# A change to a kernel

A Trainium2 kernel in Tile for eight cores. Each change is traced through the code before it is run; then its result is given, and at the end why.

## The inputs

From the reference program:

~~~python
D_MODEL = 1024
BATCH = 1
SEQ = 256
DEPTH = 2
HEAD_DIM = 64
ROPE_THETA = 10000.0
NORM_EPS = 1e-6
Q_BLOCK = 128
MLA_HEADS = 6
MLA_Q_RANK = 384
MLA_KV_RANK = 256
MLA_NOPE_DIM = 64
MLA_ROPE_DIM = 32
MLA_V_DIM = 64
SWA_HEADS = 6
SWA_KV_HEADS = 2
WINDOW = 128
DIFF_HEADS = 4
DIFF_QK_DIM = 32
DIFF_V_DIM = 64
MIX_WIDTH = MLA_HEADS * MLA_V_DIM + SWA_HEADS * HEAD_DIM + DIFF_HEADS * DIFF_V_DIM
IN_SPLITS = (
    MLA_Q_RANK, MLA_KV_RANK, MLA_ROPE_DIM,
    SWA_HEADS * HEAD_DIM, SWA_KV_HEADS * HEAD_DIM, SWA_KV_HEADS * HEAD_DIM,
    DIFF_HEADS * 2 * DIFF_QK_DIM, DIFF_HEADS * 2 * DIFF_QK_DIM, DIFF_HEADS * DIFF_V_DIM,
)
IN_WIDTH = sum(IN_SPLITS)
N_GROUPS = 4
EXPERTS_PER_GROUP = 8
TOP_K = 2
EXPERT_FF = 256
kernel_name = "hymba_style_mla_swa_diff_hmoe_encoder"
_drawn_inputs = setup_float32
def setup_float32(seed: int = 0) -> dict:
    key = jax.random.key(0)
    ks = jax.random.split(key, 32)
    def nrm(k, shape, scale):
        return jax.random.normal(k, shape, jnp.float32) * scale
    def gain(k, shape):
        return 1.0 + 0.02 * jax.random.normal(k, shape, jnp.float32)
    L, D, E, G, F = DEPTH, D_MODEL, EXPERTS_PER_GROUP, N_GROUPS, EXPERT_FF
    return {
        "x": nrm(ks[0], (BATCH, SEQ, D), 1.0),
        "attn_norm": gain(ks[1], (L, D)),
        "w_in": nrm(ks[2], (L, D, IN_WIDTH), D ** -0.5),
        "mla_q_norm": gain(ks[3], (L, MLA_Q_RANK)),
        "mla_kv_norm": gain(ks[4], (L, MLA_KV_RANK)),
        "mla_w_uq": nrm(ks[5], (L, MLA_Q_RANK, MLA_HEADS * (MLA_NOPE_DIM + MLA_ROPE_DIM)), MLA_Q_RANK ** -0.5),
        "mla_w_ukv": nrm(ks[6], (L, MLA_KV_RANK, MLA_HEADS * (MLA_NOPE_DIM + MLA_V_DIM)), MLA_KV_RANK ** -0.5),
        "swa_sink": nrm(ks[7], (L, SWA_HEADS), 0.5),
        "diff_lq1": nrm(ks[8], (L, DIFF_QK_DIM), 0.1),
        "diff_lk1": nrm(ks[9], (L, DIFF_QK_DIM), 0.1),
        "diff_lq2": nrm(ks[10], (L, DIFF_QK_DIM), 0.1),
        "diff_lk2": nrm(ks[11], (L, DIFF_QK_DIM), 0.1),
        "diff_subln": gain(ks[12], (L, DIFF_V_DIM)),
        "w_out": nrm(ks[13], (L, MIX_WIDTH, D), MIX_WIDTH ** -0.5),
        "ffn_norm": gain(ks[14], (L, D)),
        "router_group": nrm(ks[15], (L, D, G), D ** -0.5),
        "router_group_bias": nrm(ks[16], (L, G), 0.01),
        "router_expert": nrm(ks[17], (L, D, G * E), D ** -0.5),
        "router_expert_bias": nrm(ks[18], (L, G * E), 0.01),
        "w_gate": nrm(ks[19], (L, G, E, D, F), D ** -0.5),
        "w_up": nrm(ks[20], (L, G, E, D, F), D ** -0.5),
        "w_down": nrm(ks[21], (L, G, E, F, D), F ** -0.5),
        "final_norm": gain(ks[22], (D,)),
    }
def setup_float32(seed=0):
    import zlib
    import numpy as np
    out = dict(_drawn_inputs(seed))
    spreads = {}
    factors = {'mla_q_norm': 7.172,
     'mla_kv_norm': 5.093,
     'swa_sink': 63.103,
     'router_group_bias': 10.818,
     'final_norm': 22.618,
     'diff_subln': 3.912,
     'router_expert_bias': 3.796}
    for name, (base, spread) in spreads.items():
        noise = np.random.default_rng([zlib.crc32(name.encode()), seed]).standard_normal(out[name].shape)
        drawn = base * np.exp(spread * noise) if base else spread * noise
        out[name] = __import__('jax').numpy.asarray(drawn.astype(out[name].dtype))
    for name, factor in factors.items():
        out[name] = (out[name] * factor).astype(out[name].dtype)
    return out
def setup_inputs():
    return {k: jnp.asarray(v).astype(jnp.bfloat16) for k, v in setup_float32(0).items()}
~~~

## The kernel

This version passes the check below. Parts that the changes do not touch are left out, as marked.

~~~python
import math
import numpy as np
import ml_dtypes
import concourse.bass as bass
from concourse import mybir
BF = mybir.dt.bfloat16
HF = mybir.dt.float16
F32 = mybir.dt.float32
I32 = mybir.dt.int32
ACT = mybir.ActivationFunctionType
ALU = mybir.AluOpType
AX = mybir.AxisListType
EPS = 1e-6
NEG = -1e30
G8 = [list(range(8))]
WIDTHS = (96, 128, 256)
K_LO = [384, 512, 1056, 1184, 1568, 1696, 1824, 1952]
Q_LO = [0, 128, 256, 672, 736, 800, 1312, 1440]
Q_HI = [Q_LO[i] + (192 if 3 <= i < 6 else 64) for i in range(8)]
def input_shard_spec():
    e = ("core_a", "core_b", "hbm")
    return {
        "mla_w_uq": (None, None, "core_a"),
        "mla_w_ukv": (None, None, "core_a"),
        "w_out": (None, None, e),
        "router_expert": (None, None, ("core_a", "core_b")),
        "router_expert_bias": (None, ("core_a", "core_b")),
        "w_gate": (None, ("core_a", "core_b"), "hbm", None, None),
        "w_up": (None, ("core_a", "core_b"), "hbm", None, None),
        "w_down": (None, ("core_a", "core_b"), "hbm", None, None),
    }
def _cossin(dim):
    inv = 1.0 / (10000.0 ** (np.arange(0, dim, 2, dtype=np.float32) / dim))
    ang = np.arange(256, dtype=np.float32)[:, None] * inv[None, :]
    return np.cos(ang).T, np.sin(ang).T
def _rope_rows(n, dim):
    C, S, R = np.ones((n, 256), np.float32), np.zeros((n, 256), np.float32), np.zeros((n, n), np.float32)
# ... lines 38 to 49 left out
    def __init__(self):
        self.n, self.at, self.parts = 0, {}, []
# ... lines 52 to 64 left out
    def array(self):
        return np.concatenate(self.parts, axis=2)
def _tables():
# ... lines 68 to 91 left out
    for nm, tab in (("Cq", C96), ("Sq", S96)):
# ... lines 93 to 114 left out
    sm, dm = np.zeros((8, 128, 1)), np.zeros((8, 128, 2))
# ... lines 116 to 126 left out
        for t, lo, h in ((1, 64, 0), (2, 0, 1), (2, 64, 2)):
# ... lines 128 to 142 left out
    t2.add("iota1", np.tile(np.arange(1, 257)[None], (128, 1)), HF)
    t2.add("iotap", np.arange(1, 129)[:, None] + np.array([[0, 128]]), F32)
    return t0, t1, t2
def kernel(tc, ins, outs):
# ... lines 147 to 150 left out
    d_o = nc.inline_tensor(offs.astype(np.int32), name="tab_o")
    SP = nc.sync
    V_, A_, G_, PE = nc.vector, nc.scalar, nc.gpsimd, nc.tensor
    ET = mybir.EngineType
    with tc.sbuf_pool(name="cst", bufs=1) as cst, tc.sbuf_pool(name="wk", bufs=1) as wk, tc.psum_pool(
        name="ps", bufs=7
    ) as pp, tc.psum_pool(name="psw", bufs=1) as pw_, tc.manual_schedule(engines={ET.PE, ET.Activation, ET.DVE, ET.SP}):
        def T(shape, dt, name):
            return cst.tile(shape, dt, name=name, tag=name)
        def W(shape, dt, name, bufs=1):
            return wk.tile(shape, dt, name=name, tag=name, bufs=bufs)
        def P():
            return pp.tile([128, 512], F32, name="ps", tag="ps")
        A_.preload_act_table_set("natural_log_exp_and_others")
        x_tok = T([128, 2, 8, 128], BF, "x_tok")
        SP.dma_start(out=x_tok[:], in_=ins["x"][0].rearrange("(t p) (k d) -> p t k d", p=128, k=8))
        stg = T([60, 128], BF, "stg")
        stgA = T([16, 128], BF, "stgA")
        A_.dma_start(out=stgA[:], in_=ins["attn_norm"].rearrange("l (k p) -> (l k) p", p=128))
        tt = [T([128, t.n], mybir.dt.uint16, f"tt{i}") for i, t in enumerate(tabs)]
        def load_tab(i):
            if i == 0:
                SP.dma_start(out=tt[0][:], in_=d_t[0][0, :, :])
                return
            SP.dma_start(out=tt[i][:], in_=d_t[i][bass.ds(pid, 1), :, :].rearrange("o p f -> (o p) f"))
        def c(name, rows=128):
            for t, tl in zip(tabs, tt):
                if name in t.at:
                    a, b, dt = t.at[name]
                    return tl[:rows, a:b].bitcast(dt)
            raise KeyError(name)
        load_tab(0)
        pid = SP.partition_id()
        pid_g = G_.partition_id()
        ko_ = SP.value_load(d_o[bass.ds(pid, 1), 0:1], min_val=0, max_val=1952)
        ql_ = G_.value_load(d_o[bass.ds(pid_g, 1), 1:2], min_val=0, max_val=1440)
        qh_ = G_.value_load(d_o[bass.ds(pid_g, 1), 2:3], min_val=0, max_val=1504)
        wkq = [T([128, 8, 256], BF, f"wkq{l}") for l in range(2)]
        wkr = [T([128, 8, 96], BF, f"wkr{l}") for l in range(2)]
        uqr = [T([128, 3, 288], BF, f"uqr{l}") for l in range(2)]
        ukvr = [T([128, 2, 384], BF, f"ukvr{l}") for l in range(2)]
        wo = [T([128, 2, 4, 128], BF, f"wo{l}") for l in range(2)]
        wg = T([128, 4, 8, 256], BF, "wg")
        wu = T([128, 4, 8, 256], BF, "wu")
        wd = T([128, 4, 2, 1024], BF, "wd")
        for l in range(2):
            V_.memset(wkr[l][:, :, 0:64], 0.0)
        def gate(t, src):
            V_.tensor_copy(out=t, in_=src)
        def load_k(l):
            wv = ins["w_in"][l].rearrange("(k p) c -> p k c", p=128)
            SP.dma_start(out=wkq[l][:, :, 0:128], in_=wv[:, :, bass.ds(ko_, 128)])
        def load_kr(l, eng):
            wv = ins["w_in"][l].rearrange("(k p) c -> p k c", p=128)
            eng.dma_start(out=wkr[l][:, :, 64:96], in_=wv[:, :, 640:672])
        def load_q(l):
            wv = ins["w_in"][l].rearrange("(k p) c -> p k c", p=128)
            G_.dma_start(out=wkq[l][:, :, 128:192], in_=wv[:, :, bass.ds(ql_, 64)])
            G_.dma_start(out=wkq[l][:, :, 192:256], in_=wv[:, :, bass.ds(qh_, 64)])
        def load_mla(l):
            SP.dma_start(out=uqr[l][:], in_=ins["mla_w_uq"][l].rearrange("(k p) c -> p k c", p=128))
            SP.dma_start(out=ukvr[l][:], in_=ins["mla_w_ukv"][l].rearrange("(k p) c -> p k c", p=128))
        def load_out(l):
            src, w = ins["w_out"][l], wo[l]
            m = src[0:384].rearrange("(a r) c -> r a c", a=2)
            s = src[384:768].rearrange("(a r) c -> r a c", a=2)
            d = src[768:1024].rearrange("(h a r) c -> h r a c", h=2, a=2)
            SP.dma_start(out=w[:, :, 0, :], in_=m[0:128])
            SP.dma_start(out=w[0:64, :, 1, :], in_=m[128:192])
            SP.dma_start(out=w[64:128, :, 1, :], in_=s[0:64])
            SP.dma_start(out=w[:, :, 2, :], in_=s[64:192])
            SP.dma_start(out=w[0:64, :, 3, :], in_=d[0])
            SP.dma_start(out=w[64:128, :, 3, :], in_=d[1])
        def load_gu(l, e, which):
            w, nm = (wg, "w_gate") if which == 0 else (wu, "w_up")
            SP.dma_start(out=w[:, e], in_=ins[nm][l, 0, e].rearrange("(k p) f -> p k f", p=128))
        def load_down(l, e):
            SP.dma_start(out=wd[:, e], in_=ins["w_down"][l, 0, e].rearrange("(k p) f -> p k f", p=128))
        load_k(0)
        load_q(0)
        for r, nm, n in ((40, "mla_q_norm", 6), (46, "mla_kv_norm", 4), (16, "ffn_norm", 16)):
            A_.dma_start(out=stg[r : r + n, :], in_=ins[nm].rearrange("l (k p) -> (l k) p", p=128))
        A_.dma_start(out=stg[0:16, :], in_=ins["attn_norm"].rearrange("l (k p) -> (l k) p", p=128))
        A_.dma_start(out=stg[32:40, :], in_=ins["final_norm"].rearrange("(k p) -> k p", p=128))
        load_tab(1)
        load_kr(0, SP)
        load_mla(0)
        x_mine = T([128, 2, 128], BF, "x_mine")
        SP.dma_start(
            out=x_mine[:], in_=ins["x"][0].rearrange("(t p) d -> p t d", p=128)[:, :, bass.ds(pid * 128, 128)]
        )
        load_tab(2)
        stgS = T([2, 128], BF, "stgS")
        for j in range(2):
            G_.dma_start(out=stgS[:, j * 64 : j * 64 + 64], in_=ins["diff_subln"][:, :])
        snk = T([128, 12], BF, "snk")
        G_.dma_start(out=snk[:], in_=ins["swa_sink"][:, :].flatten().partition_broadcast(128))
        lq = T([128, 4, 64], BF, "lq")
        for j, nm in enumerate(("diff_lq1", "diff_lk1", "diff_lq2", "diff_lk2")):
            G_.dma_start(out=lq[:, j, :], in_=ins[nm][:, :].flatten().partition_broadcast(128))
        rb = T([128, 24], BF, "rb")
        G_.dma_start(out=rb[:, 0:8], in_=ins["router_group_bias"][:, :].flatten().partition_broadcast(128))
        G_.dma_start(out=rb[:, 8:24], in_=ins["router_expert_bias"][:, :].flatten().partition_broadcast(128))
        wr = T([128, 2, 8, 12], BF, "wr")
        def load_router():
            for l in range(2):
                SP.dma_start(out=wr[:, l, :, 0:4], in_=ins["router_group"][l].rearrange("(k p) c -> p k c", p=128))
                SP.dma_start(out=wr[:, l, :, 4:12], in_=ins["router_expert"][l].rearrange("(k p) c -> p k c", p=128))
        ones = T([128, 128], HF, "ones")
        V_.memset(ones[:], 1.0)
        onesb = T([128, 1], BF, "onesb")
# ... lines 262 to 266 left out
        qAt = T([128, 128], F32, "qA")
# ... lines 268 to 274 left out
        wb = pw_.tile([128, 512], F32, name="wb", tag="wb")
        def warm(n):
            for _ in range(n):
                PE.matmul(wb[:, 0:256], ones[:], wz[:], start=True, stop=True)
# ... lines 279 to 284 left out
        V_.memset(sct[:], 1.0)
        def exchange(dst, src, **kw):
            with tc.collective(replica_groups=G8, shared_outs=[dst], sems=1) as cc:
                (r,) = cc.sems
                inc = cc.remote_dma_broadcast_einops(dst, src, remote_sem=r, **kw)
                cc.wait_inc(r, inc, acquire=[dst])
        AG = dict(repeat="R p f -> S p R f")
        A2A = dict(rearrange="R p S f -> S p R f")
        def exchange2(*xs):
            with tc.collective(replica_groups=G8, shared_outs=[x[0] for x in xs], sems=len(xs)) as cc:
                incs = [
                    cc.remote_dma_broadcast_einops(d, s_, remote_sem=cc.sems[i], **kw) for i, (d, s_, kw) in enumerate(xs)
                ]
                for i, x in enumerate(xs):
                    cc.wait_inc(cc.sems[i], incs[i], acquire=[x[0]])
        def rsqrt_ms(out, ss, n, bias=None, rows=128):
            t = W(list(out.shape), F32, f"lnt{out.shape[1]}")
            A_.activation(t[:rows], ss, ACT.Ln, bias=eps[:rows], scale=1.0 / n)
            if bias is None:
                A_.activation(out, t[:rows], ACT.Exp, scale=-0.5)
            else:
                A_.activation(out, t[:rows], ACT.Exp, bias=bias, scale=-0.5)
        def spread(rt):
            rbc = P()
            for t in range(2):
                PE.matmul(
                    rbc[:, t * 128 : t * 128 + 128],
                    rt[:, t : t + 1].broadcast_to([128, 128]),
                    c("identf"),
                    start=True,
                    stop=True,
                )
            return rbc
        def publish(px, x_own, gi, name, final=False, lo=False, mid=None):
            pay = W([128, 258], HF, "pay", 2)
            sq = W([128, 256], BF, "sq")
            xg = W([128, 256], F32, "rkv") if final else None
            hs = [slice(h * 128, h * 128 + 128) for h in range(2)]
            def scaled(h):
                V_.tensor_scalar((xg if final else pay)[:, hs[h]], px[h][:, 0:128], gown[:, gi : gi + 1], None, ALU.mult)
# ... lines 325 to 366 left out
        V_.tensor_copy(out=gA[:], in_=pstb[:, 0:16])
        xr = W([128, 8, 258], HF, "xr", 2)
# ... lines 369 to 377 left out
        for k in range(8):
# ... lines 379 to 382 left out
            if k % 2:
                for j in (k - 1, k):
                    V_.scalar_tensor_tensor(
                        out=xl[:, j, :], in0=srcs[j], scalar=gA[:, j : j + 1], in1=xr[:, j, 0:256],
                        op0=ALU.mult, op1=ALU.subtract,
                    )
        ss = W([128, 2], F32, "ss")
        junk = W([128, 2, 1024], HF, "xtok")
        for t in range(2):
            A_.activation(
# ... lines 393 to 396 left out
        rsqrt_ms(rt[:], ss[:], 1024)
        ctx = {}
        def prep_once():
            ps2 = P()
            p2 = ps2[:].bitcast(BF)
            PE.transpose(p2[:, 0:50], stg[0:50, :], c("identb")[0:50, 0:50])
            gall = T([128, 50], F32, "gall")
            V_.tensor_copy(out=gall[:], in_=p2[:, 0:50])
            pm = P()
            pb = pm[:].bitcast(BF)
            for t in range(2):
                PE.transpose(pb[:, t * 128 : t * 128 + 128], x_mine[:, t, :], c("identb"))
            x_own = W([128, 256], F32, "xres", 2)
            A_.copy(x_own[:], pb[:, 0:256])
            gown = T([128, 5], F32, "gown")
            return gall, gown, x_own
        def prep_gown():
            tmp = T([128, 5, 8], F32, "gtmp")
            V_.tensor_tensor(
                out=tmp[:],
                in0=gall[:, 0:40].rearrange("p (l k) -> p l k", l=5),
                in1=c("own").unsqueeze(1).broadcast_to([128, 5, 8]),
                op=ALU.mult,
            )
            V_.reduce_sum(out=gown[:], in_=tmp[:], axis=AX.X)
        wuqA, wuqB, wuk, wuv, sinkT, lamv, subg = [], [], [], [], [], [], []
        for l in range(2):
# ... lines 424 to 427 left out
            G_.memset(wuqB[l][:, :, :, 0:2, 0:64], 0.0)
        def prep_mla(l, hi_eng):
            def scaled(out, src, g):
                if hi_eng is A_:
                    A_.activation(out, src, ACT.Copy, scale=g)
                else:
                    hi_eng.tensor_scalar(out, src, g, None, ALU.mult)
            steps = []
            def split(hi, lo, src, g):
                steps.append(
                    (
                        lambda: scaled(hi, src, g),
                        lambda: V_.scalar_tensor_tensor(
                            out=lo, in0=src, scalar=g, in1=hi, op0=ALU.mult, op1=ALU.subtract
                        ),
                    )
                )
            A, B, uk, uv = wuqA[l], wuqB[l], wuk[l], wuv[l]
            for k in range(2):
                r = ukvr[l][:, k, :].rearrange("p (h c) -> p h c", h=3)
                g = gall[:, 46 + l * 2 + k : 47 + l * 2 + k]
                u = [uk[:, i, k, :].rearrange("p (h c) -> p h c", h=3) for i in range(2)]
                split(u[0], u[1], r[:, :, 0:64], g)
            for k in range(3):
                r = uqr[l][:, k, :].rearrange("p (h c) -> p h c", h=3)
                g = gall[:, 40 + l * 3 + k : 41 + l * 3 + k]
                split(B[:, 0, k, 0:2, 64:96], B[:, 1, k, 0:2, 64:96], r[:, 0:2, 64:96], g)
                split(B[:, 0, k, 2, :], B[:, 1, k, 2, :], r[:, 2, :], g)
                a = [A[:, i, k, :].rearrange("p (h c) -> p h c", h=2) for i in range(2)]
                split(a[0], a[1], r[:, 0:2, 0:64], g)
            def values():
                for k in range(2):
                    r = ukvr[l][:, k, :].rearrange("p (h c) -> p h c", h=3)
                    g = gall[:, 46 + l * 2 + k : 47 + l * 2 + k]
                    scaled(uv[:, k, :].rearrange("p (h c) -> p h c", h=3), r[:, :, 64:128], g)
            return steps, values
        lsum = []
        def prep_attn(l):
            tmp = T([128, 5, 6], F32, f"sktmp{l}")
            lt = T([128, 2, 32], F32, f"lt{l}")
            ls = T([128, 2], F32, f"ls{l}")
            st = T([128, 5], F32, f"sinkT{l}")
            ng = T([128, 5], F32, f"nsink{l}")
            V_.tensor_tensor(
                out=tmp[:],
                in0=c("ssel").rearrange("p (t h) -> p t h", t=5),
                in1=snk[:, l * 6 : l * 6 + 6].unsqueeze(1).broadcast_to([128, 5, 6]),
                op=ALU.mult,
            )
            lv4 = lq[:].rearrange("p (j u) c -> p j u c", u=2)[:, :, :, l * 32 : l * 32 + 32]
            V_.tensor_tensor(out=lt[:], in0=lv4[:, :, 0, :], in1=lv4[:, :, 1, :], op=ALU.mult)
            V_.reduce_sum(out=st[:], in_=tmp[:], axis=AX.X)
            V_.reduce_sum(out=ls[:], in_=lt[:], axis=AX.X)
            V_.tensor_tensor(out=st[:], in0=st[:], in1=c("sbase"), op=ALU.add)
            V_.tensor_scalar(ng[:], st[:], -1.0, None, ALU.mult)
            sinkT.append((st, ng))
            lsum.append(ls)
        def prep_lambda(l):
            lam0 = 0.8 - 0.6 * math.exp(-0.3 * l)
            le = T([128, 2], F32, f"le{l}")
            A_.activation(le[:], lsum[l][:], ACT.Exp)
            lm = T([128, 1], F32, f"lm{l}")
            sg = T([128, 1], F32, f"sg{l}")
            lv = T([128, 1], F32, f"lv{l}")
            lsg = c("lsg")
            V_.tensor_scalar(sg[:], gsub[:, l : l + 1], 1.0 - lam0, None, ALU.mult)
            V_.scalar_tensor_tensor(
                out=lm[:], in0=le[:, 0:1], scalar=lam0, in1=le[:, 1:2], op0=ALU.add, op1=ALU.subtract
            )
            V_.scalar_tensor_tensor(out=lv[:], in0=lm[:], scalar=lsg[:, 1:2], in1=lsg[:, 0:1], op0=ALU.mult, op1=ALU.add)
            lamv.append(lv)
            subg.append(sg)
        for l in range(2):
            pk0, prr, pq0, prq = P(), P(), P(), P()
            def proj(pj, w, h, n, src, first, ks=range(8)):
                for k in ks:
                    PE.matmul(
                        pj[:n, 0:256], w[:, k, h : h + n], src[:, k, 0:256],
                        start=first and k == 0, stop=not first and k == 7,
                    )
            proj(pk0, wkq[l], 0, 128, xr, True)
            rbc = spread(rt)
            proj(pk0, wkq[l], 0, 128, xl, False)
            steps = []
            if l == 0:
                gall, gown, x_own = prep_once()
                steps, values = prep_mla(0, A_)
                for hi, _ in steps[:2]:
                    hi()
                values()
            pm = P()
            Cr = W([128, 2, 256], F32, "Cr")
            Sr = W([128, 2, 256], F32, "Sr")
# ... lines 521 to 528 left out
            for h, n in ((0, "K"), (1, "Q")):
                V_.tensor_tensor(out=Cr[:, h], in0=rbc[:, 0:256], in1=c("C" + n), op=ALU.mult)
                V_.tensor_tensor(out=Sr[:, h], in0=rbc[:, 0:256], in1=c("S" + n), op=ALU.mult)
            A_.copy(ybs[0][:], pk0[:, 0:256])
            proj(pq0, wkq[l], 128, 128, xr, True, range(6))
            PE.matmul(prr[:, 0:256], c("RK"), ybs[0][:], start=True, stop=True)
            proj(pq0, wkq[l], 128, 128, xr, True, range(6, 8))
            proj(pq0, wkq[l], 128, 128, xl, False)
            for hi, _ in steps[2:5]:
                hi()
            A_.copy(ybs[1][:], pq0[:, 0:256])
            proj(pm, wkr[l], 0, 96, xr, True, range(6))
            PE.matmul(prq[:, 0:256], c("RQ"), ybs[1][:], start=True, stop=True)
            proj(pm, wkr[l], 0, 96, xr, True, range(6, 8))
            proj(pm, wkr[l], 0, 96, xl, False)
            def rot(h, pj, pr_):
                V_.tensor_tensor(out=t1[:, h], in0=pj[:, 0:256], in1=Cr[:, h], op=ALU.mult)
                V_.tensor_tensor(out=t2[:, h], in0=pr_[:, 0:256], in1=Sr[:, h], op=ALU.mult)
            rot(0, pk0, prr)
            V_.tensor_tensor(out=ko[:], in0=t1[:, 0], in1=t2[:, 0], op=ALU.add)
            V_.tensor_tensor(out=kol[:], in0=t1[:, 0], in1=ko[:], op=ALU.subtract)
            V_.tensor_tensor(out=Rk[64:96, 0], in0=rbc[64:96, 0:256], in1=c("C96")[64:96], op=ALU.mult)
            rot(1, pq0, prq)
            half = slice(0, 4), slice(4, 8)
            qv = [t[:, half[0]].rearrange("p q b -> p (q b)") for t in (qo, qol)]
            V_.tensor_tensor(out=qv[0], in0=t1[:, 1], in1=t2[:, 1], op=ALU.add)
            A_.copy(qo[:, half[1]], qo[:, half[0]])
            V_.tensor_tensor(out=qv[1], in0=t1[:, 1], in1=qv[0], op=ALU.subtract)
            V_.tensor_tensor(out=Rk[64:96, 1], in0=rbc[64:96, 0:256], in1=c("S96")[64:96], op=ALU.mult)
            for hi, _ in steps[5:]:
                hi()
            for _, lo in steps[:2]:
                lo()
            kr = W([128, 8, 256], HF, "kr")
            qr = W([128, 8, 64], HF, "qr")
            krl = W([128, 8, 256], HF, "krl")
# ... lines 565 to 575 left out
            V = W([128, 4, 256], HF, "Vt")[:].rearrange("p a b -> p (a b)").rearrange("p (a b) -> p a b", a=2)
# ... lines 577 to 579 left out
            def keys(pk, w, m, terms):
                for n, i, src in terms:
                    for k in range(2):
                        PE.matmul(
                            pk[:m, 0:256], wuk[l][:, i, k, w], src[:, k, :],
                            start=n == 0 and k == 0, stop=n == 2 and k == 1,
                        )
            A_.copy(ym[:], pm[:96, 0:256])
            V_.tensor_tensor(out=m1[64:96, 0], in0=pm[64:96, 0:256], in1=Rk[64:96, 0], op=ALU.mult)
            for _, lo in steps[2:]:
                lo()
            if l == 0:
                prep_gown()
            A_.activation(sqk[:].rearrange("p a b -> p (a b)"), kr[:, 0:2, :].rearrange("p a b -> p (a b)"), ACT.Square)
            keys(pk, slice(0, 128), 128, ((0, 0, kr), (1, 1, kr)))
            for t in range(2):
                for j, s in enumerate((3, 6, 7)):
# ... lines 597 to 611 left out
            rsqrt_ms(rkv[:], pn[:, 0:256], 256)
            rsqrt_ms(rkt[:], pn[:, 320:322], 256)
            PE.matmul(pm2[:96, 0:256], c("R96", 96), ym[:], start=True, stop=True)
            V_.tensor_tensor(out=m1[64:96, 1], in0=pm2[64:96, 0:256], in1=Rk[64:96, 1], op=ALU.mult)
            V_.tensor_tensor(out=kB[64:96], in0=m1[64:96, 0], in1=m1[64:96, 1], op=ALU.add)
            for t in range(2):
                for k in range(2):
                    PE.matmul(
# ... lines 620 to 622 left out
                        start=k == 0,
                        stop=k == 1,
                    )
            for j in range(2):
                V_.tensor_scalar(dq[:, :, j, :], qr[:, 6:8, :], c("dmask")[:, j : j + 1], None, ALU.mult)
            for t in range(2):
                A_.copy(
                    V[:, t, 192:384].rearrange("p (a b) -> p a b", a=3),
                    pv2[:, t * 192 : t * 192 + 64].unsqueeze(1).broadcast_to([128, 3, 64]),
                )
                A_.copy(V[:, t, 384:512], pv2[:, t * 192 + 64 : t * 192 + 192])
            A_.activation(qzt[:, 1:4, :], qr[:, 3:6, :], ACT.Copy, scale=c("smask"))
            A_.activation(sqq[:], qr[:, 0:3, :].unsqueeze(2).broadcast_to([128, 3, 2, 64]), ACT.Square)
            sC, pq, sB, sA1, sA0 = P(), P(), P(), P(), P()
            qterms = [(i, src, k) for i, src in ((0, qr), (1, qr), (0, qrl)) for k in range(3)]
            for g in range(3):
                for n, (i, src, k) in enumerate(qterms):
                    PE.matmul(
                        pq[:96, g * 64 : 64 + g * 64], wuqB[l][:, i, k, g, :], src[:, k, :], start=n == 0, stop=n == 8
                    )
            PE.matmul(sC[:, 0:256], dq[:, 1].rearrange("p a b -> p (a b)"), kr[:, 5, :], start=True, stop=True)
            for n, (i, src, k) in enumerate(qterms):
                PE.matmul(pq[:, 192:256], wuqA[l][:, i, k, :], src[:, k, :], start=n == 0, stop=n == 8)
            PE.matmul(sB[:, 256:512], dq[:, 0].rearrange("p a b -> p (a b)"), kr[:, 4, :], start=True, stop=True)
            PE.matmul(sB[:, 0:256], c("isel", 64)[:, 128:256], c("maskb", 64), start=True, stop=False)
            PE.matmul(sB[:, 0:256], qzt[:, 2:4, :].rearrange("p a b -> p (a b)"), kr[:, 2, :], start=False, stop=True)
            for k in range(3):
                PE.matmul(
                    pn[:, 330:331], sqq[:, k].rearrange("p a b -> p (a b)"), ones[:, 0:1], start=k == 0, stop=k == 2
                )
            A_.copy(qb[:], pq[:96, 0:192])
            for j in range(2):
                r = slice(j * 64, j * 64 + 64)
                V_.tensor_copy(out=qAt[r, r], in_=pq[r, 192:256])
            u1 = W([96, 3, 64], F32, "u1")
            u2 = W([96, 3, 64], F32, "u2")
            V_.tensor_tensor(
# ... lines 660 to 685 left out
            PE.matmul(sA1[:, 0:256], qBt[:, 2:4, :].rearrange("p a b -> p (a b)"), kB[:], start=False, stop=True)
            PE.matmul(sA0[:, 0:256], qBt[:, 0:2, :].rearrange("p a b -> p (a b)"), kB[:], start=False, stop=True)
            if l == 0:
                gate(wo[0][0:1, 0, 0, 0:1], qrl[0:1, 0, 0:1])
                load_out(0)
                load_router()
                prep_attn(0)
                gsub = T([128, 2], F32, "gsub")
                psub = P()
                PE.transpose(psub[:].bitcast(BF)[:, 0:2], stgS[:], c("identb")[0:2, 0:2])
                V_.tensor_copy(out=gsub[:], in_=psub[:].bitcast(BF)[:, 0:2])
                rbf = T([128, 24], F32, "rbf")
                V_.tensor_copy(out=rbf[:], in_=rb[:])
            else:
                gate(wg[0:1, 0, 0, 0:1], qrl[0:1, 0, 0:1])
            for e in range(4):
                load_gu(l, e, 0)
                load_gu(l, e, 1)
            snkT, nsnk = sinkT[l]
            mx = W([128, 5], F32, "mx")
            nm = W([128, 5], F32, "nm")
            Pm = W([128, 5, 256], HF, "Pm")
            sm = W([128, 5], F32, "sm")
            sk = W([128, 5], F32, "sk")
            rc = W([128, 5], F32, "rc")
            D = W([128, 512], HF, "D")
            PT = W([128, 2, 256], F32, "PTt")[:].bitcast(HF)
            sctn = W([128, 2], F32, "sctn")
            def score(t):
                return (sA0[:, 0:256], sA1[:, 0:256], sB[:, 0:256], sB[:, 256:512], sC[:, 0:256])[t]
            def row_max(ts):
                a, b = ts[0], ts[-1] + 1
                for t in reversed(ts):
                    V_.reduce_max(out=mx[:, t : t + 1], in_=score(t), axis=AX.X)
                V_.scalar_tensor_tensor(
                    out=nm[:, a:b], in0=mx[:, a:b], scalar=-1.0 if a >= 2 else sctn[:, a:b], in1=nsnk[:, a:b],
                    op0=ALU.mult, op1=ALU.min,
                )
            def sink_arg(a, b):
                V_.tensor_tensor(out=sk[:, a:b], in0=snkT[:, a:b], in1=nm[:, a:b], op=ALU.add)
            def exps(ts):
                for t in reversed(ts):
                    A_.activation(
                        Pm[:, t, :], score(t), ACT.Exp, bias=nm[:, t : t + 1],
                        scale=sct[:, t : t + 1] if t < 2 else 1.0, accum_out=sm[:, t : t + 1],
                    )
            def diag(ts):
                a, b = ts[0], ts[-1] + 1
                V_.tensor_tensor(out=rc[:, a:b], in0=sm[:, a:b], in1=sk[:, a:b], op=ALU.add)
# ... lines 735 to 737 left out
                for t in reversed(ts):
                    if t < 3:
                        V_.tensor_scalar(D[:, t * 128 : t * 128 + 128], c("ident"), rc[:, t : t + 1], None, ALU.mult)
                    else:
                        V_.tensor_scalar(
                            D[:, 192 + t * 64 : 256 + t * 64], c("i64s"), rc[:, t : t + 1], None, ALU.mult
                        )
            def transposed(pts, ts):
                for kt in range(2):
                    for t in ts:
                        x0 = t * 128 if t < 3 else 192 + t * 64
                        x1 = x0 + (128 if t < 3 else 64)
                        PE.matmul(
                            pts[kt][:, x0:x1], Pm[:, t, kt * 128 : kt * 128 + 128], D[:, x0:x1], start=True, stop=True
                        )
            def pvmul(po, ps):
                for p in ps:
                    for j in range(2):
                        x = p * 128 + j * 64
                        for kt in range(2):
                            PE.matmul(
                                po[j * 64 : j * 64 + 64, p * 64 : p * 64 + 64],
                                V[:, kt, x : x + 64],
                                PT[:, kt, x : x + 64],
                                start=kt == 0,
                                stop=kt == 1,
                            )
            row_max((2, 3, 4))
            exps((2, 3, 4))
            V_.tensor_scalar(sctn[:], sct[:], -1.0, None, ALU.mult)
            sink_arg(2, 5)
            A_.activation(sk[:, 2:5], sk[:, 2:5], ACT.Exp)
            prep_lambda(l)
            row_max((1,))
            exps((1,))
            row_max((0,))
# ... lines 774 to 871 left out
            sel = W([128, 2, 256], HF, "selu")
            for t in range(2):
                V_.tensor_scalar(selr[:, t, 0:128], c("iota1")[:, 0:128], pos[:, t : t + 1], rt[:, t : t + 1], ALU.is_equal, ALU.mult)
            gate(wd[0:1, 0, 0, 0:1], xr[0:1, 0, 0:1])
            for e in range(4):
                load_down(l, e)
            if l == 0:
# ... lines 879 to 912 left out
            for arm in tc.Switch(arms, len(WIDTHS)):
                N = WIDTHS[arm]
# ... lines 915 to 975 left out
                def gate_up(e, ft):
                    pg = P()
                    for w, o in ((wg, 0), (wu, 256)):
                        for k in range(8):
                            PE.matmul(
                                pg[:, o : o + N],
                                w[:, e, k, ft * 128 : ft * 128 + 128],
                                xc[:, k, 0:N],
                                start=k == 0,
                                stop=k == 7,
                            )
                    return pg
# ... lines 988 to 1000 left out
                def finish(pg, e, ft):
                    si = W([128, 256], HF, "si", 3)
                    uc = W([128, 256], HF, "uc", 3)
                    A_.activation(si[:, 0:N], pg[:, 0:N], ACT.Silu)
                    V_.tensor_tensor(out=uc[:, 0:N], in0=pg[:, 256 : 256 + N], in1=cb[:, e, 0:N], op=ALU.mult)
                    V_.tensor_tensor(out=hid[:, e, ft, 0:N], in0=si[:, 0:N], in1=uc[:, 0:N], op=ALU.mult)
# ... lines 1007 to 1018 left out
                def down(m0, m, o, w):
                    py = P()
                    i = 0
                    for e in range(4):
                        for ft in range(2):
                            PE.matmul(
                                py[:m, 0:w], hid[:, e, ft, m0 : m0 + m], wd[:, e, ft, o : o + w], start=i == 0, stop=i == 7
                            )
                            i += 1
                    return py[:m, 0:w]
# ... lines 1029 to 1065 left out
        xr, _, rt = publish(pz, None, 4, "fin", final=True)
# ... lines 1067 to 1073 left out
~~~

## The check

Each version is built for the chip and then run in the instruction-level simulator with its race detector on. The run must end, and the outputs must be finite and agree with the reference within bounds. A version can fail by a data race, a semaphore race, a deadlock, NaN or inf, wrong values, a read of memory that it has not written, or a refusal by the build. The simulator fills memory that was never written with NaN and refuses most reads of bytes that still belong to an earlier tile. Tile gives a tile its slot at its first write; tiles of one tag take their slots in the order in which the code first writes them, while other ready work may be reordered; a deadlock over slots is found when the kernel is built. The race detector takes semaphore waits and drains, with what follows from them, as order. Queue order serves between TensorE's matmuls and transposes, except in the row-tile case below; on another engine it does not order a compute instruction's write after an earlier compute instruction's read, whatever the distance. It also counts as data races, when nothing orders them, two engines on one PSUM bank and 32-partition quadrant, reads included; two matmuls from different row tiles of one tiling mode into one bank and quadrant; and two Pool instructions in which different Q7 cores both read or both write the same 16 partitions, the cores being counted from each operand's start partition. A wait on an engine's compute instruction covers its earlier compute instructions. Most reads of SBUF or PSUM bytes last written under another tensor's name are refused, padding included.

## Change 1, to the kernel above

~~~diff
--- before.py
+++ after.py
@@ -161,12 +161,12 @@
             return wk.tile(shape, dt, name=name, tag=name, bufs=bufs)
         def P():
             return pp.tile([128, 512], F32, name="ps", tag="ps")
-        A_.preload_act_table_set("natural_log_exp_and_others")
         x_tok = T([128, 2, 8, 128], BF, "x_tok")
         SP.dma_start(out=x_tok[:], in_=ins["x"][0].rearrange("(t p) (k d) -> p t k d", p=128, k=8))
         stg = T([60, 128], BF, "stg")
         stgA = T([16, 128], BF, "stgA")
         A_.dma_start(out=stgA[:], in_=ins["attn_norm"].rearrange("l (k p) -> (l k) p", p=128))
+        pid_a = A_.partition_id()
         tt = [T([128, t.n], mybir.dt.uint16, f"tt{i}") for i, t in enumerate(tabs)]
         def load_tab(i):
             if i == 0:
@@ -181,10 +181,9 @@
             raise KeyError(name)
         load_tab(0)
         pid = SP.partition_id()
-        pid_g = G_.partition_id()
         ko_ = SP.value_load(d_o[bass.ds(pid, 1), 0:1], min_val=0, max_val=1952)
-        ql_ = G_.value_load(d_o[bass.ds(pid_g, 1), 1:2], min_val=0, max_val=1440)
-        qh_ = G_.value_load(d_o[bass.ds(pid_g, 1), 2:3], min_val=0, max_val=1504)
+        ql_ = A_.value_load(d_o[bass.ds(pid_a, 1), 1:2], min_val=0, max_val=1440)
+        qh_ = A_.value_load(d_o[bass.ds(pid_a, 1), 2:3], min_val=0, max_val=1504)
         wkq = [T([128, 8, 256], BF, f"wkq{l}") for l in range(2)]
         wkr = [T([128, 8, 96], BF, f"wkr{l}") for l in range(2)]
         uqr = [T([128, 3, 288], BF, f"uqr{l}") for l in range(2)]
@@ -205,8 +204,8 @@
             eng.dma_start(out=wkr[l][:, :, 64:96], in_=wv[:, :, 640:672])
         def load_q(l):
             wv = ins["w_in"][l].rearrange("(k p) c -> p k c", p=128)
-            G_.dma_start(out=wkq[l][:, :, 128:192], in_=wv[:, :, bass.ds(ql_, 64)])
-            G_.dma_start(out=wkq[l][:, :, 192:256], in_=wv[:, :, bass.ds(qh_, 64)])
+            A_.dma_start(out=wkq[l][:, :, 128:192], in_=wv[:, :, bass.ds(ql_, 64)])
+            A_.dma_start(out=wkq[l][:, :, 192:256], in_=wv[:, :, bass.ds(qh_, 64)])
         def load_mla(l):
             SP.dma_start(out=uqr[l][:], in_=ins["mla_w_uq"][l].rearrange("(k p) c -> p k c", p=128))
             SP.dma_start(out=ukvr[l][:], in_=ins["mla_w_ukv"][l].rearrange("(k p) c -> p k c", p=128))
@@ -226,36 +225,38 @@
             SP.dma_start(out=w[:, e], in_=ins[nm][l, 0, e].rearrange("(k p) f -> p k f", p=128))
         def load_down(l, e):
             SP.dma_start(out=wd[:, e], in_=ins["w_down"][l, 0, e].rearrange("(k p) f -> p k f", p=128))
+        for r, nm, n in ((0, "attn_norm", 16), (16, "ffn_norm", 16)):
+            A_.dma_start(out=stg[r : r + n, :], in_=ins[nm].rearrange("l (k p) -> (l k) p", p=128))
         load_k(0)
+        for r, nm, n in ((40, "mla_q_norm", 6), (46, "mla_kv_norm", 4)):
+            A_.dma_start(out=stg[r : r + n, :], in_=ins[nm].rearrange("l (k p) -> (l k) p", p=128))
+        A_.dma_start(out=stg[32:40, :], in_=ins["final_norm"].rearrange("(k p) -> k p", p=128))
         load_q(0)
-        for r, nm, n in ((40, "mla_q_norm", 6), (46, "mla_kv_norm", 4), (16, "ffn_norm", 16)):
-            A_.dma_start(out=stg[r : r + n, :], in_=ins[nm].rearrange("l (k p) -> (l k) p", p=128))
-        A_.dma_start(out=stg[0:16, :], in_=ins["attn_norm"].rearrange("l (k p) -> (l k) p", p=128))
-        A_.dma_start(out=stg[32:40, :], in_=ins["final_norm"].rearrange("(k p) -> k p", p=128))
+        A_.preload_act_table_set("natural_log_exp_and_others")
+        load_kr(0, SP)
         load_tab(1)
-        load_kr(0, SP)
         load_mla(0)
         x_mine = T([128, 2, 128], BF, "x_mine")
         SP.dma_start(
             out=x_mine[:], in_=ins["x"][0].rearrange("(t p) d -> p t d", p=128)[:, :, bass.ds(pid * 128, 128)]
         )
         load_tab(2)
-        stgS = T([2, 128], BF, "stgS")
-        for j in range(2):
-            G_.dma_start(out=stgS[:, j * 64 : j * 64 + 64], in_=ins["diff_subln"][:, :])
         snk = T([128, 12], BF, "snk")
         G_.dma_start(out=snk[:], in_=ins["swa_sink"][:, :].flatten().partition_broadcast(128))
         lq = T([128, 4, 64], BF, "lq")
         for j, nm in enumerate(("diff_lq1", "diff_lk1", "diff_lq2", "diff_lk2")):
             G_.dma_start(out=lq[:, j, :], in_=ins[nm][:, :].flatten().partition_broadcast(128))
+        stgS = T([2, 128], BF, "stgS")
+        for j in range(2):
+            G_.dma_start(out=stgS[:, j * 64 : j * 64 + 64], in_=ins["diff_subln"][:, :])
         rb = T([128, 24], BF, "rb")
         G_.dma_start(out=rb[:, 0:8], in_=ins["router_group_bias"][:, :].flatten().partition_broadcast(128))
         G_.dma_start(out=rb[:, 8:24], in_=ins["router_expert_bias"][:, :].flatten().partition_broadcast(128))
         wr = T([128, 2, 8, 12], BF, "wr")
-        def load_router():
-            for l in range(2):
-                SP.dma_start(out=wr[:, l, :, 0:4], in_=ins["router_group"][l].rearrange("(k p) c -> p k c", p=128))
-                SP.dma_start(out=wr[:, l, :, 4:12], in_=ins["router_expert"][l].rearrange("(k p) c -> p k c", p=128))
+        load_out(0)
+        for l in range(2):
+            SP.dma_start(out=wr[:, l, :, 0:4], in_=ins["router_group"][l].rearrange("(k p) c -> p k c", p=128))
+            SP.dma_start(out=wr[:, l, :, 4:12], in_=ins["router_expert"][l].rearrange("(k p) c -> p k c", p=128))
         ones = T([128, 128], HF, "ones")
         V_.memset(ones[:], 1.0)
         onesb = T([128, 1], BF, "onesb")
@@ -386,6 +387,11 @@
                         out=xl[:, j, :], in0=srcs[j], scalar=gA[:, j : j + 1], in1=xr[:, j, 0:256],
                         op0=ALU.mult, op1=ALU.subtract,
                     )
+        ps2 = P()
+        p2 = ps2[:].bitcast(BF)
+        PE.transpose(p2[:, 0:50], stg[0:50, :], c("identb")[0:50, 0:50])
+        gall = T([128, 50], F32, "gall")
+        V_.tensor_copy(out=gall[:], in_=p2[:, 0:50])
         ss = W([128, 2], F32, "ss")
         junk = W([128, 2, 1024], HF, "xtok")
         for t in range(2):
@@ -397,11 +403,6 @@
         rsqrt_ms(rt[:], ss[:], 1024)
         ctx = {}
         def prep_once():
-            ps2 = P()
-            p2 = ps2[:].bitcast(BF)
-            PE.transpose(p2[:, 0:50], stg[0:50, :], c("identb")[0:50, 0:50])
-            gall = T([128, 50], F32, "gall")
-            V_.tensor_copy(out=gall[:], in_=p2[:, 0:50])
             pm = P()
             pb = pm[:].bitcast(BF)
             for t in range(2):
@@ -409,7 +410,7 @@
             x_own = W([128, 256], F32, "xres", 2)
             A_.copy(x_own[:], pb[:, 0:256])
             gown = T([128, 5], F32, "gown")
-            return gall, gown, x_own
+            return gown, x_own
         def prep_gown():
             tmp = T([128, 5, 8], F32, "gtmp")
             V_.tensor_tensor(
@@ -508,13 +509,6 @@
             proj(pk0, wkq[l], 0, 128, xr, True)
             rbc = spread(rt)
             proj(pk0, wkq[l], 0, 128, xl, False)
-            steps = []
-            if l == 0:
-                gall, gown, x_own = prep_once()
-                steps, values = prep_mla(0, A_)
-                for hi, _ in steps[:2]:
-                    hi()
-                values()
             pm = P()
             Cr = W([128, 2, 256], F32, "Cr")
             Sr = W([128, 2, 256], F32, "Sr")
@@ -529,12 +523,17 @@
             for h, n in ((0, "K"), (1, "Q")):
                 V_.tensor_tensor(out=Cr[:, h], in0=rbc[:, 0:256], in1=c("C" + n), op=ALU.mult)
                 V_.tensor_tensor(out=Sr[:, h], in0=rbc[:, 0:256], in1=c("S" + n), op=ALU.mult)
+            steps = []
+            if l == 0:
+                steps, values = prep_mla(0, A_)
+                for hi, _ in steps[:5]:
+                    hi()
             A_.copy(ybs[0][:], pk0[:, 0:256])
             proj(pq0, wkq[l], 128, 128, xr, True, range(6))
             PE.matmul(prr[:, 0:256], c("RK"), ybs[0][:], start=True, stop=True)
             proj(pq0, wkq[l], 128, 128, xr, True, range(6, 8))
             proj(pq0, wkq[l], 128, 128, xl, False)
-            for hi, _ in steps[2:5]:
+            for hi, _ in steps[5:]:
                 hi()
             A_.copy(ybs[1][:], pq0[:, 0:256])
             proj(pm, wkr[l], 0, 96, xr, True, range(6))
@@ -547,6 +546,8 @@
             rot(0, pk0, prr)
             V_.tensor_tensor(out=ko[:], in0=t1[:, 0], in1=t2[:, 0], op=ALU.add)
             V_.tensor_tensor(out=kol[:], in0=t1[:, 0], in1=ko[:], op=ALU.subtract)
+            for _, lo in steps[:2]:
+                lo()
             V_.tensor_tensor(out=Rk[64:96, 0], in0=rbc[64:96, 0:256], in1=c("C96")[64:96], op=ALU.mult)
             rot(1, pq0, prq)
             half = slice(0, 4), slice(4, 8)
@@ -555,10 +556,6 @@
             A_.copy(qo[:, half[1]], qo[:, half[0]])
             V_.tensor_tensor(out=qv[1], in0=t1[:, 1], in1=qv[0], op=ALU.subtract)
             V_.tensor_tensor(out=Rk[64:96, 1], in0=rbc[64:96, 0:256], in1=c("S96")[64:96], op=ALU.mult)
-            for hi, _ in steps[5:]:
-                hi()
-            for _, lo in steps[:2]:
-                lo()
             kr = W([128, 8, 256], HF, "kr")
             qr = W([128, 8, 64], HF, "qr")
             krl = W([128, 8, 256], HF, "krl")
@@ -588,9 +585,6 @@
             V_.tensor_tensor(out=m1[64:96, 0], in0=pm[64:96, 0:256], in1=Rk[64:96, 0], op=ALU.mult)
             for _, lo in steps[2:]:
                 lo()
-            if l == 0:
-                prep_gown()
-            A_.activation(sqk[:].rearrange("p a b -> p (a b)"), kr[:, 0:2, :].rearrange("p a b -> p (a b)"), ACT.Square)
             keys(pk, slice(0, 128), 128, ((0, 0, kr), (1, 1, kr)))
             for t in range(2):
                 for j, s in enumerate((3, 6, 7)):
@@ -612,8 +606,6 @@
             rsqrt_ms(rkv[:], pn[:, 0:256], 256)
             rsqrt_ms(rkt[:], pn[:, 320:322], 256)
             PE.matmul(pm2[:96, 0:256], c("R96", 96), ym[:], start=True, stop=True)
-            V_.tensor_tensor(out=m1[64:96, 1], in0=pm2[64:96, 0:256], in1=Rk[64:96, 1], op=ALU.mult)
-            V_.tensor_tensor(out=kB[64:96], in0=m1[64:96, 0], in1=m1[64:96, 1], op=ALU.add)
             for t in range(2):
                 for k in range(2):
                     PE.matmul(
@@ -623,8 +615,19 @@
                         start=k == 0,
                         stop=k == 1,
                     )
+            if l == 0:
+                gown, x_own = prep_once()
+                values()
+                prep_gown()
+                prep_attn(0)
+            A_.activation(sqk[:].rearrange("p a b -> p (a b)"), kr[:, 0:2, :].rearrange("p a b -> p (a b)"), ACT.Square)
             for j in range(2):
                 V_.tensor_scalar(dq[:, :, j, :], qr[:, 6:8, :], c("dmask")[:, j : j + 1], None, ALU.mult)
+            gate(wg[0:1, 0, 0, 0:1], qrl[0:1, 0, 0:1])
+            for e in range(4):
+                load_gu(l, e, 0)
+                if e < 3:
+                    load_gu(l, e, 1)
             for t in range(2):
                 A_.copy(
                     V[:, t, 192:384].rearrange("p (a b) -> p a b", a=3),
@@ -633,17 +636,19 @@
                 A_.copy(V[:, t, 384:512], pv2[:, t * 192 + 64 : t * 192 + 192])
             A_.activation(qzt[:, 1:4, :], qr[:, 3:6, :], ACT.Copy, scale=c("smask"))
             A_.activation(sqq[:], qr[:, 0:3, :].unsqueeze(2).broadcast_to([128, 3, 2, 64]), ACT.Square)
+            V_.tensor_tensor(out=m1[64:96, 1], in0=pm2[64:96, 0:256], in1=Rk[64:96, 1], op=ALU.mult)
+            V_.tensor_tensor(out=kB[64:96], in0=m1[64:96, 0], in1=m1[64:96, 1], op=ALU.add)
             sC, pq, sB, sA1, sA0 = P(), P(), P(), P(), P()
             qterms = [(i, src, k) for i, src in ((0, qr), (1, qr), (0, qrl)) for k in range(3)]
+            for n, (i, src, k) in enumerate(qterms):
+                PE.matmul(pq[:, 192:256], wuqA[l][:, i, k, :], src[:, k, :], start=n == 0, stop=n == 8)
+            PE.matmul(sC[:, 0:256], dq[:, 1].rearrange("p a b -> p (a b)"), kr[:, 5, :], start=True, stop=True)
+            PE.matmul(sB[:, 256:512], dq[:, 0].rearrange("p a b -> p (a b)"), kr[:, 4, :], start=True, stop=True)
             for g in range(3):
                 for n, (i, src, k) in enumerate(qterms):
                     PE.matmul(
                         pq[:96, g * 64 : 64 + g * 64], wuqB[l][:, i, k, g, :], src[:, k, :], start=n == 0, stop=n == 8
                     )
-            PE.matmul(sC[:, 0:256], dq[:, 1].rearrange("p a b -> p (a b)"), kr[:, 5, :], start=True, stop=True)
-            for n, (i, src, k) in enumerate(qterms):
-                PE.matmul(pq[:, 192:256], wuqA[l][:, i, k, :], src[:, k, :], start=n == 0, stop=n == 8)
-            PE.matmul(sB[:, 256:512], dq[:, 0].rearrange("p a b -> p (a b)"), kr[:, 4, :], start=True, stop=True)
             PE.matmul(sB[:, 0:256], c("isel", 64)[:, 128:256], c("maskb", 64), start=True, stop=False)
             PE.matmul(sB[:, 0:256], qzt[:, 2:4, :].rearrange("p a b -> p (a b)"), kr[:, 2, :], start=False, stop=True)
             for k in range(3):
@@ -653,7 +658,20 @@
             A_.copy(qb[:], pq[:96, 0:192])
             for j in range(2):
                 r = slice(j * 64, j * 64 + 64)
-                V_.tensor_copy(out=qAt[r, r], in_=pq[r, 192:256])
+                A_.copy(qAt[r, r], pq[r, 192:256])
+            mx = W([128, 5], F32, "mx")
+            nm = W([128, 5], F32, "nm")
+            Pm = W([128, 5, 256], HF, "Pm")
+            sm = W([128, 5], F32, "sm")
+            sk = W([128, 5], F32, "sk")
+            rc = W([128, 5], F32, "rc")
+            D = W([128, 512], HF, "D")
+            PT = W([128, 2, 256], F32, "PTt")[:].bitcast(HF)
+            sctn = W([128, 2], F32, "sctn")
+            def score(t):
+                return (sA0[:, 0:256], sA1[:, 0:256], sB[:, 0:256], sB[:, 256:512], sC[:, 0:256])[t]
+            for t in (4, 3):
+                V_.reduce_max(out=mx[:, t : t + 1], in_=score(t), axis=AX.X)
             u1 = W([96, 3, 64], F32, "u1")
             u2 = W([96, 3, 64], F32, "u2")
             V_.tensor_tensor(
@@ -686,36 +704,14 @@
             PE.matmul(sA1[:, 0:256], qBt[:, 2:4, :].rearrange("p a b -> p (a b)"), kB[:], start=False, stop=True)
             PE.matmul(sA0[:, 0:256], qBt[:, 0:2, :].rearrange("p a b -> p (a b)"), kB[:], start=False, stop=True)
             if l == 0:
-                gate(wo[0][0:1, 0, 0, 0:1], qrl[0:1, 0, 0:1])
-                load_out(0)
-                load_router()
-                prep_attn(0)
                 gsub = T([128, 2], F32, "gsub")
                 psub = P()
                 PE.transpose(psub[:].bitcast(BF)[:, 0:2], stgS[:], c("identb")[0:2, 0:2])
-                V_.tensor_copy(out=gsub[:], in_=psub[:].bitcast(BF)[:, 0:2])
                 rbf = T([128, 24], F32, "rbf")
-                V_.tensor_copy(out=rbf[:], in_=rb[:])
-            else:
-                gate(wg[0:1, 0, 0, 0:1], qrl[0:1, 0, 0:1])
-            for e in range(4):
-                load_gu(l, e, 0)
-                load_gu(l, e, 1)
             snkT, nsnk = sinkT[l]
-            mx = W([128, 5], F32, "mx")
-            nm = W([128, 5], F32, "nm")
-            Pm = W([128, 5, 256], HF, "Pm")
-            sm = W([128, 5], F32, "sm")
-            sk = W([128, 5], F32, "sk")
-            rc = W([128, 5], F32, "rc")
-            D = W([128, 512], HF, "D")
-            PT = W([128, 2, 256], F32, "PTt")[:].bitcast(HF)
-            sctn = W([128, 2], F32, "sctn")
-            def score(t):
-                return (sA0[:, 0:256], sA1[:, 0:256], sB[:, 0:256], sB[:, 256:512], sC[:, 0:256])[t]
             def row_max(ts):
                 a, b = ts[0], ts[-1] + 1
-                for t in reversed(ts):
+                for t in ts[:1]:
                     V_.reduce_max(out=mx[:, t : t + 1], in_=score(t), axis=AX.X)
                 V_.scalar_tensor_tensor(
                     out=nm[:, a:b], in0=mx[:, a:b], scalar=-1.0 if a >= 2 else sctn[:, a:b], in1=nsnk[:, a:b],
@@ -767,6 +763,9 @@
             V_.tensor_scalar(sctn[:], sct[:], -1.0, None, ALU.mult)
             sink_arg(2, 5)
             A_.activation(sk[:, 2:5], sk[:, 2:5], ACT.Exp)
+            if l == 0:
+                V_.tensor_copy(out=gsub[:], in_=psub[:].bitcast(BF)[:, 0:2])
+                V_.tensor_copy(out=rbf[:], in_=rb[:])
             prep_lambda(l)
             row_max((1,))
             exps((1,))
@@ -872,6 +871,8 @@
             sel = W([128, 2, 256], HF, "selu")
             for t in range(2):
                 V_.tensor_scalar(selr[:, t, 0:128], c("iota1")[:, 0:128], pos[:, t : t + 1], rt[:, t : t + 1], ALU.is_equal, ALU.mult)
+            gate(wu[0:1, 3, 0, 0:1], xr[0:1, 0, 0:1])
+            load_gu(l, 3, 1)
             gate(wd[0:1, 0, 0, 0:1], xr[0:1, 0, 0:1])
             for e in range(4):
                 load_down(l, e)
~~~

### Trace

1. The diff, hunk by hunk.
 - The table preload moves below `load_q`, and `pid_a = A_.partition_id()` is new.
 - `ql_`, `qh_` and the two `load_q` DMAs move from Pool to Activation.
 - The `stg` loads are reordered, and `load_kr` goes before `load_tab(1)`.
 - The `stgS` loads move after `lq`. `load_out(0)` and the router loads become ungated early SP DMAs.
 - `ps2`/`gall` (one "ps" slot) moves out of `prep_once` to before the first norm.
 - The `steps[:5]`, `steps[5:]` and low parts are respread over A and V.
 - `values()` (writes `wuv[0]`), `prep_once`, `prep_gown` and `prep_attn(0)` move below the t/k matmul loop that follows `R96`.
 - The `sqk` square moves from before `keys` to the same place.
 - `m1[64:96, 1]` and `kB` move down, so `pm2` lives longer.
 - The `wg`/`wu` loads move up, with `wu[:, 3]` deferred to the `wd` loads behind its own gate.
 - The `pq` groups are reordered, the `qAt` copies go to A, and the row maxima of t = 4, 3 are hoisted. `row_max` now reduces only `ts[:1]`.
 - The copies of `gsub` and `rbf` move after `sink_arg(2, 5)`.

2. Query loads on Activation. `ql_ = A_.value_load(d_o[bass.ds(pid_a, 1), 1:2], ...)` uses a register of the same engine that issues `A_.dma_start(... bass.ds(ql_, 64))`. The DMAs are plain bf16 copies, and the Trainium skill's page on DMA allows those from ACT. The columns stay 128:192 and 192:256 of `wkq[l]`. No stale Pool register remains in `load_q`. Legal.

3. `stg` coverage. The rows written are 0:16, 16:32, 40:46, 46:50 and 32:40, which together are 0:50. The transpose reads `stg[0:50, :]`. Every row has a writer, traced earlier in the code than the read. `p2[:, 0:50]` is 100 bytes of one bank. `prep_gown` and `prep_mla` now read the outer `gall`, which is assigned before them.

4. Early weight loads. `load_out(0)` writes `wo[0]` rows 0:128 of columns 0 and 2 and both halves of 1 and 3; nothing wrote it before. `wr` is filled for both layers. For `wg`/`wu`, experts 0, 1, 2 load both and expert 3 loads only `wg`; then `load_gu(l, 3, 1)` loads `wu[:, 3]` before `gate_up`. All four pairs are filled in each layer. The gate reads `qrl[0:1, 0, 0:1]`; `qrl` was already read in the old code by the `qterms` matmuls just below, so it is a received tile at that stage.

5. Row maxima. Does `row_max((2, 3, 4))` lose t = 3, 4? The loop is now `for t in ts[:1]`, so t = 2. Columns 4 and 3 come from `for t in (4, 3): V_.reduce_max(...)`, traced after `sC[:, 0:256]` and `sB[:, 256:512]` are written. `row_max((1,))` and `row_max((0,))` each still reduce their single column. The combination over 2:5 then has all three columns. `sB[:, 0:256]` is also written before the hoisted maxima in trace order, so the bank dependency puts V after those matmuls. No mask is lost.

6. PSUM slots: seven under tag "ps". With the move, `prep_once` takes one tile while `pv2`, `pn`, `pk`, `pkb`, `pm2` and `pv` are live, which is seven. `x_own` is copied on A right after the two transposes and frees it. `pm2` is freed by the moved V multiply, which precedes in V order anything that needs `sC` or `sB`. `psub` is held until the moved `gsub` copy, and of the "ps" tiles the V work before that copy needs only score tiles already computed. The printed lines show no cycle; some tile lifetimes lie in lines left out.

7. The `pq` order: `pq[:, 192:256]` runs n = 0 to 8 complete, then each g in `pq[:96, ...]` runs complete. No two groups are open at once in the bank, so a start flag destroys no partial sum. `A_.copy(qAt[r, r], pq[r, 192:256])` is a legal PSUM read to SBUF.

8. `sqk`: who reads it, and is that read still after the write? The old order was `A_.activation(sqk..., kr[:, 0:2, :]..., ACT.Square)`, then `keys(...)`, the t/j loop, lines left out, then `rsqrt_ms(rkv[:], pn[:, 0:256], 256)` and `rsqrt_ms(rkt[:], pn[:, 320:322], 256)`. The divisor 256 is the KV rank, and `kr[:, 0:2, :]` is the KV latent in two blocks of 128. So `pn[:, 0:256]` and `pn[:, 320:322]` are sums of those squares, produced by matmuls on `sqk` that must stand before the two `rsqrt_ms` calls, in the left-out lines 597 to 611. The diff does not touch those lines.

9. In the new text the square stands after both `rsqrt_ms` calls, after the `R96` matmul and after the t/k loop. At l = 0 the matmuls that make `pn` are thus traced before any write of `sqk`. The only printed write of `sqk` is the moved one. Does any wait save it? Tile takes dependencies from trace order, so the later write becomes a write after a read, not the producer. PE would read `sqk` before A has stored anything in it. At l = 1 the read would again precede that trip's write.

10. `values()`: same question. It alone in print writes layer 0's `uv[:, k, :]`, that is `wuv[0]`. The loop `for t in range(2): for k in range(2): PE.matmul(... start=k == 0, stop=k == 1)` accumulates over the two KV blocks per token tile. `pv2` holds the other values: its first 64 columns are broadcast to three heads and its next 128 go to columns 384:512, matching the slots 3, 6, 7 of the earlier t/j loop. The remaining `V[:, t, 0:192]` is three MLA heads of 64, the width of `wuv`, so this loop is the MLA value projection, although its operand line is left out. The new `values()` call comes after the loop's closing bracket. For l = 0 the stationary or moving weights would be read at (t, k) = (0, 0), (0, 1), (1, 0), (1, 1) before A writes either block.

11. Could layer 0's `wuv` get its data elsewhere? `prep_mla(0, A_)` only returns `values`, and `steps` fills `wuqA`, `wuqB` and `wuk` alone. The left-out lines 424 to 427 allocate the tiles and could at most clear them; cleared weights would give zero values. `wuk` itself is safe: `steps[:2]` high and low are issued before `keys`.

12. The remaining moves. `prep_attn(0)` still precedes `snkT, nsnk = sinkT[l]`. `gsub` is copied before `prep_lambda(0)` reads it. `kB` is written before the `sA1` and `sA0` matmuls. These hold.

13. Weighing. Steps 8 to 11 give two reads traced ahead of their only printed writers, `sqk` and then `wuv[0]`, both in the first layer and on every schedule. The `sqk` read comes first. Memory that was never written holds NaN, but the read itself should be caught before a NaN is reported, whether by the build, which has no slot for an unwritten tile, or by the simulator. The forecast is a read of memory never written; NaN is the next most likely label. The operand lines of the readers are hidden, which leaves some doubt.

Verdict before the run: it reads memory that it has not written, or goes out of bounds (chance of passing: 6 in 100).

### Result

The version read memory that it had not written, or went out of bounds.

~~~text
concourse.bass_interp.WorkerFailure: Worker process crashed during simulation: 1 (exit code 1), 2 (exit code 1), 3 (exit code 1), 4 (exit code 1), 5 (exit code 1), 6 (exit code 1), 7 (exit code 1), 8 (exit code 1)
Worker 1 raised RuntimeError: Attempt to read data for sbuf tensor sqk_407 (id: 73) accessed memory that's uninitialized
(The other workers' errors are in this exception's `raised`, and on stderr.)
~~~

## Trying a fix

Steps 8 and 9 found this fault: the message's tensor `sqk_407` is the tile `sqk`, uninitialized in worker 1, the only worker whose error is printed. Its square goes back before `keys`. Step 10's likely second instance, `wuv[0]`, needs `values()` ahead of the t/k loop; before `keys` also covers left-out lines.

~~~diff
--- before.py
+++ after.py
@@ -586,4 +586,7 @@
             for _, lo in steps[2:]:
                 lo()
+            A_.activation(sqk[:].rearrange("p a b -> p (a b)"), kr[:, 0:2, :].rearrange("p a b -> p (a b)"), ACT.Square)
+            if l == 0:
+                values()
             keys(pk, slice(0, 128), 128, ((0, 0, kr), (1, 1, kr)))
             for t in range(2):
@@ -618,8 +621,6 @@
             if l == 0:
                 gown, x_own = prep_once()
-                values()
                 prep_gown()
                 prep_attn(0)
-            A_.activation(sqk[:].rearrange("p a b -> p (a b)"), kr[:, 0:2, :].rearrange("p a b -> p (a b)"), ACT.Square)
             for j in range(2):
                 V_.tensor_scalar(dq[:, :, j, :], qr[:, 6:8, :], c("dmask")[:, j : j + 1], None, ALU.mult)
~~~

Both writers now precede their likely readers, so Tile can make PE wait for A. They need only `kr`, `ukvr[0]` and `gall`, all produced earlier, and neither takes PSUM. `prep_once` stays put, so the order of "ps" slots that the build accepted is unchanged. The remaining risk is a later fault that the first read hid, perhaps among the moved loads, row maxima or copies whose neighbours are left out. A pass is more likely than not. Chance of passing: 85 in 100.

The patched version passed the check.

The pass confirms that the two moves together suffice; the patched version was not run on a chip. It cures the fault and keeps the rest of the change, giving up only the late places of the square and of `values()`. The second move was not tested alone, and it rests on a guess at left-out lines: that they read `wuv[0]`. By the printed order `values()` could also stand further up, where layer 0's high parts are issued.

## Why change 1 failed

The deciding rule comes from the code's order and the message: Tile derives dependencies from trace order, so a write traced after its readers becomes a write after a read, and no reader waits for it. Before the change the square stood ahead of `keys`, and `values()` ran near the top of layer 0's trip.

A chip would likely give wrong values too (not run): the reading engine has no wait on the square, so the norms would come from sums of whatever SBUF held.

The trace in hindsight. The forecast was right. Steps 8 and 9 decided it, and they hold. Step 1 is loose on one move: `prep_attn(0)` already stood below the t/k loop and moved up to its new place. Step 8 infers the `pn` matmuls from left-out lines; the message bears out that something reads the tile before its write. Step 10 infers the value projection from widths, with its operand line left out; the patched version has `values()` earlier, but no run shows that failure by itself. Step 13 left open whether the build or the simulator would object; the simulator did. The patched version keeps the moves of steps 2 to 7 and 12, so those doubts close for the check.

To carry over. When a producer is moved down a Tile trace, find the results that its consumers feed, even where the consumers are not shown, and check that the write still stands before the first of them.
